# A change to a kernel

A Trainium2 kernel in raw Bass. Each change is traced through the code before it is run; then its result is given, and at the end why.

## The inputs

From the reference program:

~~~python
D_MODEL = 1024
BATCH = 1
SEQ = 256
DEPTH = 1
N_ATTN_HEADS = 8
SUB_HEAD_DIM = 64
V_HEAD_DIM = 2 * SUB_HEAD_DIM
ATTN_WIDTH = N_ATTN_HEADS * V_HEAD_DIM
ROPE_THETA = 10000.0
Q_BLOCK = 128
LAMBDA_BASE = 0.8
LAMBDA_AMP = 0.6
LAMBDA_RATE = 0.3
LRU_WIDTH = 1024
LRU_BLOCKS = 8
LRU_BLOCK_DIM = LRU_WIDTH // LRU_BLOCKS
CONV_WIDTH = 4
CONV_PAD_LEFT = (CONV_WIDTH - 1) // 2
CONV_PAD_RIGHT = CONV_WIDTH - 1 - CONV_PAD_LEFT
LRU_C = 8.0
N_DIRECTIONS = 2
N_GATED_BRANCHES = 2
PROJ_WIDTH = 3 * ATTN_WIDTH + 2 * LRU_WIDTH + N_GATED_BRANCHES * D_MODEL
SPLIT_POINTS = (ATTN_WIDTH, 2 * ATTN_WIDTH, 3 * ATTN_WIDTH,
                3 * ATTN_WIDTH + LRU_WIDTH, 3 * ATTN_WIDTH + 2 * LRU_WIDTH)
N_GROUPS = 4
EXPERTS_PER_GROUP = 4
N_EXPERTS = N_GROUPS * EXPERTS_PER_GROUP
TOP_K_IN_GROUP = 2
EXPERT_HIDDEN = 512
TOKEN_BLOCK = 128
RMS_EPS = 1e-6
DEPTH_2 = 2
HEAD_DIM = 64
N_HEADS = 4
BRANCH_WIDTH = N_HEADS * HEAD_DIM
N_BRANCHES = 4
MLA_Q_RANK = 192
MLA_V_DIM = 64
def setup_inputs(seed=0):
    out = dict(first_inputs(seed))
    for name, value in second_inputs(seed + 1).items():
        if name != "x":
            out[name + "_2"] = value
    return out
def setup_inputs(seed=0):
    import zlib
    import numpy as np
    out = dict(_drawn_inputs(seed))
    spreads = {}
    factors = {'q_norm_gain': 4.316,
     'k_norm_gain': 2.798,
     'lambda_k2': 5.161,
     'lru_ba': 8.0,
     'lru_bi': 5.261,
     'b_group_router': 4.428,
     'b_expert_router': 3.267,
     'mla_q_norm_2': 8.0,
     'mla_kv_norm_2': 8.0,
     'nsa_pos_2': 4.771,
     'nsa_b1_2': 8.0,
     'nsa_b2_2': 8.0,
     'b_merge_2': 8.0}
    for name, (base, spread) in spreads.items():
        noise = np.random.default_rng([zlib.crc32(name.encode()), seed]).standard_normal(out[name].shape)
        drawn = base * np.exp(spread * noise) if base else spread * noise
        out[name] = __import__('jax').numpy.asarray(drawn.astype(out[name].dtype))
    for name, factor in factors.items():
        out[name] = (out[name] * factor).astype(out[name].dtype)
    return out
~~~

## The kernel

This version passes the check below. Parts that the changes do not touch are left out, as marked.

~~~python
import math
from contextlib import ExitStack
import numpy as np
import concourse.bass as bass
from concourse import mybir
P = 128
SEQ = 256
NT = SEQ // P
D = 1024
NC = D // P
PROJ = 7168
HEADS = 8
SUB = 64
VD = 2 * SUB
CONV = 4
EXPERTS = 16
GROUPS = 4
PER_GROUP = EXPERTS // GROUPS
HIDDEN = 512
LAYERS = 2
PROJ2 = 3564
H2 = 4
HD = 64
BW = H2 * HD
MQ, MKV, MN, MR = 192, 128, 64, 32
MQK = MN + MR
CMP_BLOCK, CMP_STRIDE, CMP_HID = 32, 16, 128
N_CMP = (SEQ - CMP_BLOCK) // CMP_STRIDE + 1
NCP = 16
EPS = 1e-6
LAM_INIT = 0.8 - 0.6 * math.exp(-0.3 * 0)
NEG = -1e30
SLOT = 2048
DENSE, SPARSE, MEDIUM = 3, 12, 4
AQ, AK, AV, AG = 0, 256, 512, 768
BCQ, BCKV, BKPE, BG = 1024, 1216, 1344, 1376
CQ, CKC, CKS, CVS, CKW, CVW, CGT, CG = 1632, 1888, 2016, 2080, 2144, 2208, 2272, 2284
DQ, DK, DV, DG = 2540, 2796, 3052, 3308
def param_table():
    widths = [("ident", P), ("g1", NC), ("g2", NC), ("qg", SUB), ("kg", SUB), ("lam", 4 * SUB), ("subln", 1),
              ("conv_w", CONV * NC), ("conv_b", NC), ("ba", 2 * NC), ("bi", 2 * NC), ("lru_lam", 2 * NC),
              ("bg", 2 * NC), ("router_b", 20), ("router_w", NC * 20), ("cos", NT * 32), ("sin", NT * 32),
              ("mcos", NT * 16), ("msin", NT * 16), ("first", GROUPS)]
    return offsets(widths)
def layer_param_table():
    return offsets([("ng", NC), ("mqg", 2), ("mkvg", 1), ("pos", CMP_BLOCK), ("b1", 2), ("w2", 2 * HD), ("b2k", 1),
                    ("b2v", HD), ("bm", 4 * NC)])
def offsets(widths):
    at, table = 0, {}
    for name, n in widths:
        table[name] = (at, n)
        at += n
    return table, at
PARAMS, N_PARAMS = param_table()
LAYER_PARAMS, N_LAYER_PARAMS = layer_param_table()
OWN_DVE, OWN_ACT = 109, 7
MASKS = ["dist", "causal", "count", "strict", "strict_neg"]
SLOPES = [2.0 ** (-8.0 * (i + 1) / 8) for i in range(8)]
SLOPES_A, SLOPES_C = SLOPES[0::2], SLOPES[1::2]
class Own:
    def __init__(self, eng, sem, base=0):
        self.eng, self.sem, self.base, self.n = eng, sem, base, 0
    def done(self, instruction):
        instruction.then_inc(self.sem, 1)
        self.n += 1
        return instruction
    def wait(self):
        if self.n:
            self.eng.wait_ge(self.sem, self.n + self.base)
def two_blocks(nc, w, out, dbg=None):
    f32, f32r = mybir.dt.float32, mybir.dt.float32r
    ALU, ACT, AX = mybir.AluOpType, mybir.ActivationFunctionType, mybir.AxisListType
    ctx = ExitStack()
    with ctx:
        def sb(name, shape, dt=f32):
# ... lines 76 to 82 stand in the diff
        act_hi = sb("act_high", [P, NC, SEQ], f32r)
        act_lo = sb("act_low", [P, NC, SEQ], f32r)
        with nc.sbuf_tensor("mid_scratch", [P, 2 * SLOT], f32) as mid_scratch:
            pass
        mid_hi = sb("mid_high", [P, NC, SEQ], f32r)
        mid_lo = sb("mid_low", [P, NC, SEQ], f32r)
        x_tm = sb("x_tokens", [P, NT, D])
        par = sb("params", [P, N_PARAMS])
        tiny = sb("tiny", [P, 264])
        layer_par = sb("layer_params", [P, N_LAYER_PARAMS])
        extra = sb("extra", [P, 240])
        order_i = sb("expert_order", [P, EXPERTS], mybir.dt.int32)
        place_i = sb("pair_places", [P, SPARSE], mybir.dt.int32)
        with nc.sbuf_tensor("arena", [P, 12 * SLOT], f32) as arena:
            pass
        with ExitStack() as overlay:
            def over(name, n, dt=f32r):
                return overlay.enter_context(nc.sbuf_tensor(name, [P, n], dt))
            over("moe_scratch", 3 * SLOT, f32)
            whi_third, wlo_third = over("weights_high_third", SLOT), over("weights_low_third", SLOT)
            xn_hi, xn_lo = (over(name, SLOT)[:, :].rearrange("p (t n) -> p t n", t=NT) for name in ("xn_high", "xn_low"))
            picked = [[over(f"picked_{half}{b}", SLOT)[:, :].rearrange("p (c t) -> p c t", c=NC)
                       for half in ("high", "low")] for b in range(2)]
        with ExitStack() as overlay:
            over("moe_scratch_again", 7 * SLOT, f32)
            pair_rows = over("pair_rows", 2 * SLOT, f32)[:, :].rearrange("p (t z n) -> p t z n", t=NT, z=2)
        pairs = nc.dram_tensor("pairs", (2 * SEQ, D), f32, kind="Internal").ap()
        psum = ctx.enter_context(nc.psum_tensor("psum", [P, 8 * 512], f32))
        def slot(n, k=1):
            return arena[:, n * SLOT:(n + k) * SLOT]
        def fm(n):
            return slot(n).rearrange("p (c t) -> p c t", c=NC)
        def tm(n):
            return slot(n).rearrange("p (t n) -> p t n", t=NT)
        def prm(name, a=0, b=None):
            at, n = PARAMS[name]
            return par[:, at + a:at + (n if b is None else b)]
        def lpar(name, a=0, b=None):
            at, n = LAYER_PARAMS[name]
            return layer_par[:, at + a:at + (n if b is None else b)]
        def bank(b, n=1):
            return psum[:, b * 512:(b + n) * 512]
        ident = prm("ident")
        tiny_at = [0]
        def small(n):
            a = tiny_at[0]
            tiny_at[0] += n
            assert tiny_at[0] <= 264
            return tiny[:, a:a + n]
        raw_ready = [sem(f"raw_ready{s}") for s in range(RAW_SLOTS + len(MORE_RAW))]
        hi_ready = sem("hi_ready")
        lo_ready = sem("lo_ready")
        tile_used = sem("tile_used")
        branch_added = sem("branch_added")
        block_free = [sem(f"block_free{p}") for p in range(2)]
        par_in = sem("params_in")
        x_in = [sem(f"x_in{t}") for t in range(NT)]
        act_own, dve_own = sem("act_own"), sem("dve_own")
        norm_ss = sem("norm_sums")
        x_rows = sem("x_rows_complete")
        out_rows = sem("first_rows_out")
        eps_set = sem("epsilon_set")
        norm_rt = sem("norm_roots")
        norm_rs = sem("norm_scales")
        src_ready = sem("turn_source")
        turned = sem("turned")
        turned_hi = sem("turned_hi")
        turned_lo = sem("turned_lo")
        conv_ready = sem("conv_ready")
        lru_w_in = sem("lru_weights_in")
        lru_mm = sem("lru_products")
        lru_sig = sem("lru_sigmoids")
        lru_y = sem("lru_exponents")
        lru_ta = sem("lru_decay_and_root")
        lru_ix = sem("lru_gated_input")
        lru_scan = sem("lru_scans")
        lru_sp = sem("lru_softplus")
        y_sum = sem("y_lru_sum")
        mid_hi_ready = sem("mid_high_ready")
        mid_lo_ready = sem("mid_low_ready")
# ... lines 163 to 169 left out
        a_exp = sem("a_exp")
        a_diff = sem("a_diff")
        a_turned = sem("a_turned")
        a_pt = sem("a_pt")
        a_pv = sem("a_pv")
        a_out = sem("a_out")
        qk_squared = sem("qk_squared")
        qk_sums = sem("qk_sums")
        y_gate_halved = sem("gate_bias_halved")
        o_rt = sem("o_roots")
        merged_ready = sem("merged_ready")
        router_split = sem("router_split")
        router_mm = sem("router_products")
        route_exp = sem("route_exchange")
        layer_par_in = sem("layer_vectors_in")
        mask_in, layer_in, gain_in = sem("masks_in"), sem("layer_params_in"), sem("gain_in")
        l_act_own, l_dve_own = sem("layer_act_own"), sem("layer_dve_own")
        prep_pe = sem("prepared_pe")
        prep_act = sem("prepared_act")
        prep_dve = sem("prepared_dve")
        gates_ready = sem("branch_gates")
        bias_halved = sem("merge_bias_halved")
        l_scores = sem("l_scores")
        l_logs = sem("l_logs")
        l_shift = sem("l_shift")
        l_exp = sem("l_exp")
        l_turned = sem("l_turned")
        l_copied = sem("l_copied")
        l_pv = sem("l_pv")
        l_out = sem("l_out")
        out_ready, stored = sem("out_ready"), sem("stored")
        hid_hi = sem("hidden_high")
        up_rows = sem("first_up_rows")
        hid_rows = sem("first_hidden_rows")
        hid_lo = sem("hidden_low")
        counting = sem("count_constants")
        xn_split = sem("xn_split")
        chosen = sem("experts_chosen")
        counted = sem("places_counted")
        ordered = sem("experts_ordered")
        one_hot = sem("one_hot")
        gathered = sem("gathered")
        picked_hi = sem("picked_high")
        picked_lo = sem("picked_low")
        place_mm = sem("place_products")
        placed = sem("places_ready")
        s_silu = sem("sparse_silu")
        s_hid = sem("sparse_hidden")
        s_turn = sem("sparse_turned")
        s_hi = sem("sparse_hidden_high")
        s_lo = sem("sparse_hidden_low")
        s_out = sem("sparse_out")
        scattered = [sem(f"scattered{b}") for b in range(2)]
        pairs_clear = sem("pairs_clear")
        zeroed = sem("pairs_zeroed")
        rows_in = [sem(f"pair_rows_in{t}") for t in range(NT)]
        tiles, blocks = [], []
        def k_major(m, k0, c0, n=512):
            return m[k0:k0 + 512, c0:c0 + n].rearrange("(k p) n -> p k n", p=P)
        def matrix(m, order, n_last=512):
            for j in order:
                n = n_last if j == order[-1] else 512
                for h in range(2):
                    tiles.append((k_major(m, 512 * h, 512 * j, n), n))
        T_IN = 0
        w_in = w["w_in"][0]
        matrix(w_in, [6, 7, 8, 9, 0, 1, 2, 3, 4, 5, 10, 11, 12, 13])
        T_LRUO = len(tiles)
        matrix(w["w_lru_o"][0], [0, 1])
        T_ATTNO = len(tiles)
        matrix(w["w_attn_o"][0], [0, 1])
        T_OUT = len(tiles)
        OUT_ORDER = [(0, 0), (1, 0), (0, 1), (1, 1)]
        tiles += [(k_major(w["w_out"][0], 512 * h, 512 * j), 512) for j, h in OUT_ORDER]
        T_MOE = len(tiles)
        tiles += [(None, 512)] * (6 * EXPERTS)
        T_LAYERS = len(tiles)
        COLUMN_BLOCKS = [0, 1, 5, 6, 4, 2, 3]
        for j in COLUMN_BLOCKS:
            tiles += [(None, min(512, PROJ2 - 512 * j))] * 2
# ... lines 250 to 256 stand in the diff
            at = raw_slot(i)
            return raw[:, at, 0:4 * n] if at < RAW_SLOTS else slot(MORE_RAW[at - RAW_SLOTS])[:, 0:4 * n]
        def raw_landed(eng, i, r=0):
            eng.wait_ge(raw_ready[raw_slot(i)], 16 * (len(earlier_in_slot(i)) + 1) + r * (16 // RAW_SLOTS))
        SMALL_AT, at = [], T_MOE + 32
        for j in range(SPARSE - MEDIUM):
            SMALL_AT.append(at)
            at += 6 + 2 - j % 2
        AMID = [n for j, a in enumerate(SMALL_AT) for n in range(a + 4, a + 6 - j % 2)]
        PLAIN = [n for a, b in zip(SMALL_AT, SMALL_AT[1:] + [at]) for n in range(a, b) if n not in AMID]
        SPLIT = [n for n in range(T_MOE, T_LAYERS) if n not in PLAIN]
        def in_third(i):
            return ring_slot(i) == 2
        def ring_slot(i):
            return SPLIT.index(i) % 3 if T_MOE <= i < T_LAYERS else i % SPLIT_SLOTS
        def before_in_ring(i):
            return SPLIT[SPLIT.index(i) - 3] if T_MOE + 2 < i < T_LAYERS else i - 3 if i == T_MOE + 2 else i - SPLIT_SLOTS
        def hi_tile(i):
            return whi_third[:, :] if in_third(i) else whi[:, ring_slot(i), :]
        def lo_tile(i):
            return wlo_third[:, :] if in_third(i) else wlo[:, ring_slot(i), :]
        def half_at(part, n):
            return slice(1024 * part, 1024 * part + 2 * n)
        def chunk_at(k, n):
            at = 1024 * (k // 2) + k % 2 * n
            return slice(at, at + n)
        def pair(g):
            return bank(2 * (g % 2), 2)
        block = ctx.enter_context(nc.Block())
        def halves_of(n, r=0):
            return 2 * n + r * 2
        def split_halves(n, r=0):
            return halves_of(n - sum(i < n for i in PLAIN), r)
        def load_tile(sp, i, r=0, source=None):
            before = max(earlier_in_slot(i), default=None)
            if before in PLAIN:
                sp.wait_ge(tile_used, halves_of(before + 1))
            elif before is not None:
                sp.wait_ge(lo_ready, split_halves(before + 1, r))
            elif i >= RAW_SLOTS:
                sp.wait_ge(place_mm, 4)
            src, n = source or tiles[i]
            sp.dma_start(raw_tile(i, n).rearrange("p (k n) -> p k n", k=src.shape[1]), src)\
                .then_inc(raw_ready[raw_slot(i)], 16)
        def high(act, i, r=0, parts=(0, 1)):
            n = tiles[i][1]
            raw_landed(act, i, r)
            for part in parts:
                cols = slice(2 * n * part, 2 * n * part + 2 * n)
                if i >= SPLIT_SLOTS:
                    act.wait_ge(tile_used, halves_of(before_in_ring(i), r) + part + 1)
                nc.scalar.activation(hi_tile(i)[:, half_at(part, n)], raw_tile(i, n)[:, cols], ACT.Copy)\
                    .then_inc(hi_ready, 1)
        def low(dve, i, r=0, parts=(0, 1)):
            n = tiles[i][1]
            for part in parts:
                cols = slice(2 * n * part, 2 * n * part + 2 * n)
                dve.wait_ge(hi_ready, split_halves(i, r) + part + 1)
                dve.tensor_tensor(lo_tile(i)[:, half_at(part, n)], raw_tile(i, n)[:, cols],
                                  hi_tile(i)[:, half_at(part, n)].bitcast(f32), ALU.subtract).then_inc(lo_ready, 1)
        def block_read(eng, g):
            eng.wait_ge(block_free[g % 2], g // 2 + 1)
        n_ss, n_rt, n_rs = small(2), small(2), small(2)
        eps, root_of_eps = small(1), small(1)
        xn = tm(11)
        def roots_ready(act):
            act.wait_ge(eps_set, 1)
            nc.scalar.activation(root_of_eps, eps, ACT.Sqrt)
        def norm_act(act, k, t):
            nc.scalar.activation(tm(5)[:, t, :], x_tm[:, t, :], ACT.Square, accum_out=n_ss[:, t:t + 1])\
                .then_inc(norm_ss, 1)
            act.wait_ge(norm_ss, 2 * k + t + 1)
            nc.scalar.activation(n_rt[:, t:t + 1], n_ss[:, t:t + 1], ACT.Sqrt, bias=eps, scale=1.0 / D)\
                .then_inc(norm_rt, 1)
        def scale_dve(dve, k, t):
            dve.wait_ge(norm_rt, 2 * k + t + 1)
            dve.reciprocal(n_rs[:, t:t + 1], n_rt[:, t:t + 1]).then_inc(norm_rs, 1)
            dve.wait_ge(norm_rs, 2 * k + t + 1)
        def norm_dve(dve, k, t):
            scale_dve(dve, k, t)
            dve.tensor_scalar(xn[:, t, :], x_tm[:, t, :], n_rs[:, t:t + 1], None, ALU.mult).then_inc(src_ready, 1)
        def rows_bank(c, t):
            return bank(4 + 2 * t + c // 4)[:, c % 4 * P:(c % 4 + 1) * P]
        def turn_rows_pe(pe, k, src, t):
            pe.wait_ge(src_ready, 2 * k + t + 1)
            if t == 0:
                pe.wait_ge(turned_lo, 4 * k)
            for c in range(NC):
                last = pe.transpose(rows_bank(c, t), src[:, t, c * P:(c + 1) * P], ident)
                if c % 4 == 3:
                    last.then_inc(turned, 1)
        def turn_rows_act(act, k, hi, gain, t):
            for c in range(NC):
                if c % 4 == 0:
                    act.wait_ge(turned, 4 * k + 2 * t + c // 4 + 1)
                last = nc.scalar.activation(hi[:, c, t * P:(t + 1) * P], rows_bank(c, t), ACT.Copy, scale=gain(c))
                if c % 4 == 3:
                    last.then_inc(turned_hi, 1)
        def turn_rows_dve(dve, k, hi, lo, gain, t):
            for c in range(NC):
                if c % 4 == 0:
                    dve.wait_ge(turned_hi, 4 * k + 2 * t + c // 4 + 1)
                cols = slice(t * P, (t + 1) * P)
                last = dve.scalar_tensor_tensor(lo[:, c, cols], rows_bank(c, t), gain(c), hi[:, c, cols].bitcast(f32),
                                                ALU.mult, ALU.subtract)
                if c % 4 == 3:
                    last.then_inc(turned_lo, 1)
        def turn_pe(pe, k, src):
            for t in range(NT):
                turn_late_pe(pe, k, src, t)
        def turn_late_pe(pe, k, src, t):
            pe.wait_ge(src_ready, 2 * k + t + 1)
            if t == 0 and k:
                pe.wait_ge(turned_lo, 4 * k)
            for c in range(NC):
                b, at = c // 2, c % 2 * SEQ + t * P
                last = pe.transpose(bank(4 + b)[:, at:at + P], src[:, t, c * P:(c + 1) * P], ident)
                if t and c % 2:
# ... lines 375 to 393 left out
        def half_ready(pe, i, k, r=0):
            if k % 2 == 0:
                pe.wait_ge(lo_ready, split_halves(i, r) + k // 2 + 1)
# ... lines 397 to 1046 left out
        def gate_at(i):
            return M0 + 6 if i == 0 else M0 + 4 + 6 * i if i < MEDIUM else SMALL_AT[i - MEDIUM]
        def up_at(i):
            return gate_at(i) + 2
        def down_at(i):
# ... lines 1052 to 1054 left out
            return SMALL_AT[j] + 6 - j % 2
# ... lines 1056 to 1064 left out
        AMID_TILES = [[DENSE_TILES[2 + AMID.index(n)] for n in range(a + 4, a + 6 - j % 2)] for j, a in enumerate(SMALL_AT)]
# ... lines 1066 to 1463 left out
        def dense_add(dve, d, n, before):
            g = DB_DOWN[d] + n
            dve.wait_ge(tile_used, halves_of(D_DOWN[d][n] + 1))
            dve.wait_ge(block_free[before % 2], before // 2 + 1)
# ... lines 1468 to 1733 left out
        def moe_sp(sp):
# ... lines 1735 to 1752 left out
            before = None
            for i in range(MEDIUM):
# ... lines 1755 to 1757 left out
                if i:
                    down(down_at(i - 1), before)
                before = e
# ... lines 1761 to 1763 left out
            down(down_at(MEDIUM - 1), before)
# ... lines 1765 to 1811 left out
        TB, BB = T_LAYERS, T_MOE // 2 + 16
# ... lines 1813 to 1871 left out
        def layer_pe(pe, l):
# ... lines 1873 to 1895 left out
            def prepare(kind):
# ... lines 1897 to 1951 left out
                elif kind == "cmp":
# ... lines 1953 to 1962 left out
                    for half in range(2):
                        i = TB + W_CMP + half
                        for n in range(16):
                            if n % 8 == 0:
                                pe.wait_ge(lo_ready, split_halves(i, r) + n // 8 + 1)
# ... lines 1968 to 2263 left out
        def layer_dve(dve, l):
# ... lines 2265 to 2380 left out
                    for h in range(H2):
                        own.done(dve.tensor_tensor_scan(p[:, h, ::-1], mask["strict"][:, t, 0:n][:, ::-1], p[:, h, ::-1],
                                                        0.0, ALU.mult, ALU.add))
                    own.wait()
                    own.done(dve.tensor_tensor(p, s, p, ALU.subtract))
                    own.wait()
                    if t:
                        dve.nop().then_inc(block_free[(BB + D_SCORES) % 2], 1)
                    dve.tensor_tensor(p, p, rows_mask("strict_neg"), ALU.add).then_inc(l_shift, 1)
                    return
                if kind in ("A", "slc", "win"):
                    for h in range(H2):
                        own.done(dve.scalar_tensor_tensor(p[:, h, :], mask["dist"][:, t, 0:n],
                                                          (SLOPES_A if kind == "A" else SLOPES_C)[h], s[:, h, :],
                                                          ALU.mult, ALU.add))
                    if kind == "A":
                        own.wait()
                        own.done(dve.tensor_tensor(p, p, rows_mask("count"), ALU.add))
                elif kind == "B":
                    own.done(dve.tensor_tensor(p, s, rows_mask("causal"), ALU.add))
                else:
                    own.done(dve.tensor_tensor(p, s, c_mask[:, t, :, :], ALU.add))
                own.wait()
                if kind != "cmp":
                    dve.tensor_reduce(l_nb, p, AX.X, ALU.max, negate=True).then_inc(l_shift, 1)
                else:
                    own.done(dve.tensor_reduce(l_nb, p, AX.X, ALU.max, negate=True))
                    own.wait()
                    dve.tensor_scalar(l_nb, l_nb, 1e20, None, ALU.min).then_inc(l_shift, 1)
            def factors(g, kind, t):
                if kind == "D":
                    return None
                dve.wait_ge(l_exp, g + 1 + l * NG)
                if kind == "cmp":
                    own.done(dve.tensor_scalar(l_sum, l_sum, 1e-30, None, ALU.max))
                    own.wait()
                own.done(dve.reciprocal(l_rs, l_sum))
                own.wait()
                if kind in ("A", "B"):
                    return l_rs
                j = ("cmp", "slc", "win").index(kind)
                own.done(dve.tensor_tensor(l_co, l_rs, proj[:, t, CGT + j:CGT + 12:3], ALU.mult))
                own.wait()
                return l_co
            def output(g, kind, t, factor):
                br = {"A": 0, "B": 1, "cmp": 2, "slc": 2, "win": 2, "D": 3}[kind]
                y = y_tm[:, t, BW * br:BW * br + BW]
                y4 = y.rearrange("p (h n) -> p h n", h=4)
                gate = proj[:, t, (AG, BG, CG, DG)[br]:(AG, BG, CG, DG)[br] + BW]
                o = bank(7)[:, 0:BW]
                o4 = o.rearrange("p (h n) -> p h n", h=4)
                dve.wait_ge(l_pv, FIRST_ROUND[g + 1] + l * NR)
                if kind == "D":
                    dve.tensor_tensor(y, o, gate, ALU.mult).then_inc(l_out, 1)
                elif kind in ("A", "B"):
                    own.done(dve.tensor_tensor(y4, o4, bc(factor, [P, 4, HD]), ALU.mult))
                    own.wait()
                    dve.tensor_tensor(y, y, gate, ALU.mult).then_inc(l_out, 1)
                elif kind == "cmp":
                    dve.tensor_tensor(y4, o4, bc(factor, [P, 4, HD]), ALU.mult).then_inc(l_out, 1)
                else:
                    part = probs[g % 2][:, 0, :]
                    own.done(dve.tensor_tensor(part.rearrange("p (h n) -> p h n", h=4), o4,
                                               bc(factor, [P, 4, HD]), ALU.mult))
                    own.wait()
                    if kind == "slc":
                        dve.tensor_tensor(y, y, part, ALU.add).then_inc(l_out, 1)
                    else:
                        own.done(dve.tensor_tensor(y, y, part, ALU.add))
                        own.wait()
                        dve.tensor_tensor(y, y, gate, ALU.mult).then_inc(l_out, 1)
            def begin(g):
                if g >= 2:
                    dve.wait_ge(l_turned, FIRST_ROUND[g - 1] + l * NR)
                    dve.wait_ge(l_out, g - 1 + l * NG)
                arguments(g, *GROUPS_L[g])
            feed(0)
            dve.wait_ge(layer_par_in, 16 + l * 16)
            dve.tensor_scalar(lpar("bm"), lpar("bm"), 0.5, None, ALU.mult).then_inc(bias_halved, 1)
            feed(1)
# ... lines 2461 to 2466 stand in the diff
            silu(0, AG)
            own.wait()
            factor = factors(0, "A", 0)
            begin(1)
            output(0, "A", 0, factor)
            feed(5)
            factor = factors(1, "A", 1)
            feed(6)
            dve.wait_ge(l_out, 1 + l * NG)
            output(1, "A", 1, factor)
            feed(7)
            prepare("D")
            feed(12, (0,))
            begin(2)
            feed(12, (1,))
            begin(3)
            feed(13)
            own.wait()
            output(2, "D", 0, None)
            means()
            dve.wait_ge(gates_ready, 3 + 3 * l)
            silu(1, BG)
            feed(G[0])
            scaled()
            output(3, "D", 1, None)
            feed(G[1])
            for g, (kind, t) in enumerate(GROUPS_L):
                if g < 4:
                    continue
                if PREPARED[g]:
                    prepare(kind)
                    begin(g)
                if (kind, t) == ("B", 0):
                    feed(G[5])
                factor = factors(g, kind, t)
                if g + 1 < NG and not PREPARED[g + 1]:
                    begin(g + 1)
                dve.wait_ge(l_out, g - 1 + l * NG)
                if (kind, t) == ("B", 1):
                    feed(G[6])
                output(g, kind, t, factor)
                if (kind, t) == ("B", 1):
                    feed(G[7])
                if kind != "B":
                    feed(G[g + 4])
            dve.wait_ge(l_out, NG + l * NG)
            dve.nop().then_inc(src_ready, 2)
            turn_dve(dve, k + 1, mid_hi, mid_lo, HALF)
            for half in range(2):
                g = BB + B_BRANCH - 2 + half
                dve.wait_ge(block_free[g % 2], g // 2 + 1 + rb)
            def merged_low(half):
                dve.wait_ge(mid_hi_ready, 2 * l + 4 + half)
                cs4 = slice(4 * half, 4 * half + 4)
                dve.scalar_tensor_tensor(act_lo[:, cs4, :], fm(0)[:, cs4, :], 0.5, act_hi[:, cs4, :].bitcast(f32), ALU.mult,
                                         ALU.subtract).then_inc(mid_lo_ready, 1)
            def add_parts(half):
                g = BB + B_BRANCH + 4 * half + 3
                m = merged_part(half, 0)
                dve.wait_ge(block_free[g % 2], g // 2 + 1 + rb)
                dve.wait_ge(branch_added, half + 1 + 2 * l)
                own.done(dve.tensor_tensor(m, m, merged_part(half, 3), ALU.add))
                own.wait()
                dve.tensor_tensor(m, m, merged_part(half, 1), ALU.add).then_inc(merged_ready, 1)
            for half in range(2):
                for br in range(4):
                    g = BB + B_BRANCH + 4 * half + br
                    gate = gates[:, 2048 * br + 1024 * half:2048 * br + 1024 * half + 1024]
                    dve.wait_ge(tile_used, halves_of(TB + branch_tile(half, br), r) + br % 2 + 1)
                    dve.scalar_tensor_tensor(merged_part(half, br), gate, 1.0, pair(g), ALU.add, ALU.mult)\
                        .then_inc(block_free[g % 2], 1)
                    if br % 2:
                        feed(branch_tile(half, br))
                    if half and br == 0:
                        add_parts(0)
                    if half and br == 1:
                        merged_low(0)
            add_parts(1)
            merged_low(1)
            for n in range(2):
# ... lines 2547 to 2549 left out
            dve.wait_ge(x_rows, 5 + 2 * l)
            if l + 1 < LAYERS:
                norm_dve(dve, l + 3, 0)
                low(dve, TB, r + L_TILES)
            else:
                last_dve(dve, 0)
            dve.wait_ge(tile_used, halves_of(TB + W_OUT + 4, r))
            add_rows(dve, 1)
            free_both(dve, 6 + 2 * l)
            return own
        def merged_part(half, br):
            at = 1024 * half + (0 if br == 0 else 2048 * br)
            return arena[:, at:at + 1024]
        def layer_params(pool, l):
            pool.dma_start(layer_par[:, :], w["layer_params"][bass.ds(l, 1)].rearrange("o k n -> (o k) n"))\
                .then_inc(layer_par_in, 16)
        def layer_pool(pool, l):
            rb = l * (L_BLOCKS // 2)
            for half in range(2):
                for br in (1, 2):
                    g = BB + B_BRANCH + 4 * half + br
                    pool.wait_ge(block_free[g % 2], g // 2 + 1 + rb)
                pool.tensor_tensor(merged_part(half, 1), merged_part(half, 1), merged_part(half, 2), ALU.add)\
                    .then_inc(branch_added, 1)
        def layer_sp(sp, l):
            r = l * L_TILES
            def one(name):
                return w[name][bass.ds(l, 1)]
            def rows4(m, k0, c0, n=512):
                return m[:, k0:k0 + 512, c0:c0 + n].rearrange("o (k p) n -> p (o k) n", p=P), n
            for i in range(W_GATE):
                j = COLUMN_BLOCKS[i // 2]
                load_tile(sp, TB + i, r, rows4(one("w_in_2"), 512 * (i % 2), 512 * j, min(512, PROJ2 - 512 * j)))
            def merge(n):
                m = one("w_merge_2")[:, n // 4]
                load_tile(sp, TB + gate_tile(n), r, rows4(m, 512 * (n % 2), 512 * (n // 2 % 2)))
            for n in range(GATES_FIRST):
                merge(n)
            for half in range(2):
                src = one("nsa_w1")[:, :, SLOT * half:SLOT * half + SLOT].rearrange("o p (k n) -> p (o k) n", k=4)
                load_tile(sp, TB + W_CMP + half, r, (src, 512))
            for n in range(GATES_FIRST, 16):
                merge(n)
            for half in range(2):
                for br in (0, 2):
                    rows = one("w_branch_2")[:, br:br + 2, :, 512 * half:512 * half + 512]
                    load_tile(sp, TB + branch_tile(half, br), r,
                              (rows.rearrange("o b (k p) n -> p (o b k) n", p=P), 512))
            for n, (j, h) in enumerate(OUT_ORDER):
                load_tile(sp, TB + W_OUT + n, r, rows4(one("w_out_2"), 512 * h, 512 * j))
        gain_row = slot(4)[:, 0:D]
        def last_act(act):
            roots_ready(act)
            for t in range(NT):
                act.wait_ge(x_rows, 3 + 2 * LAYERS + t)
                norm_act(act, LAYERS + 2, t)
        def last_dve(dve, t):
            dve.wait_ge(gain_in, 16)
            scale_dve(dve, LAYERS + 2, t)
            dve.scalar_tensor_tensor(xn[:, t, :], x_tm[:, t, :], n_rs[:, t:t + 1], gain_row, ALU.mult, ALU.mult)\
                .then_inc(out_ready, 1)
        def last_sp(sp):
            for t in range(NT):
                sp.wait_ge(out_ready, t + 1)
                sp.dma_start(out[0][t * P:(t + 1) * P, :], xn[:, t, :]).then_inc(stored, 16)
            sp.wait_ge(stored, 16 * NT)
        @block.sync
        def _(sp):
            for t in range(NT):
                sp.dma_start(x_tm[:, t, :], w["x"][0][t * P:(t + 1) * P, :]).then_inc(x_in[t], 16)
            for i in range(T_MOE):
                load_tile(sp, i)
            moe_sp(sp)
            for l in range(LAYERS):
                layer_sp(sp, l)
            last_sp(sp)
        @block.gpsimd
        def _(pool):
            pool.wait_ge(lo_ready, halves_of(2))
            layer_params(pool, 0)
# ... lines 2630 to 2635 stand in the diff
                    pool.wait_ge(block_free[g % 2], g // 2 + 1 + l * (L_BLOCKS // 2))
                flat = "o k n -> (o k) n"
                up = w["mla_w_uq_2"][bass.ds(l, 1)]
                pool.dma_start(uq[:, 0, :], up[:, 0:P].rearrange(flat)).then_inc(layer_in, 16)
                pool.dma_start(uq[0:MQ - P, 1, :], up[:, P:MQ].rearrange(flat)).then_inc(layer_in, 16)
                pool.dma_start(ukv, w["mla_w_ukv_2"][bass.ds(l, 1)].rearrange(flat)).then_inc(layer_in, 16)
                if l + 1 < LAYERS:
                    for g in (BB + B_BRANCH - 2, BB + B_BRANCH - 1):
                        pool.wait_ge(block_free[g % 2], g // 2 + 1 + l * (L_BLOCKS // 2))
                    layer_params(pool, l + 1)
                layer_pool(pool, l)
            pool.wait_ge(mid_lo_ready, 2 * LAYERS + 3)
            pool.dma_start(gain_row, w["final_gain"]).then_inc(gain_in, 16)
        @block.tensor
        def _(pe):
            first_pe(pe)
            moe_pe(pe)
            for l in range(LAYERS):
                layer_pe(pe, l)
        @block.vector
# ... lines 2656 to 2662 stand in the diff
            last_dve(dve, 1)
        @block.scalar
        def _(act):
            act.dma_start(par[:, :], w["params"]).then_inc(par_in, 16)
            first_act(act)
            moe_act(act)
            for l in range(LAYERS):
                own = layer_act(act, l)
                assert own.n == OWN_ACT, own.n
            last_act(act)
DEVICE = ["x", "w_in", "lru_wa", "lru_wi", "w_lru_o", "w_attn_o", "w_out", "w_expert_gate", "w_expert_up",
          "w_expert_down", "w_in_2", "mla_w_uq_2", "mla_w_ukv_2", "w_branch_2", "w_merge_2", "w_out_2"]
def rotary(dim):
    pos = np.arange(SEQ, dtype=np.float32)
    inv = np.float32(10000.0) ** (-np.arange(0, dim, 2, dtype=np.float32) / np.float32(dim))
    ang = (pos[:, None] * inv[None, :]).astype(np.float32)
    lay = lambda a: a.reshape(NT, P, dim // 2).transpose(1, 0, 2).reshape(P, -1).astype(np.float32)
    return lay(np.cos(ang)), lay(np.sin(ang))
def masks():
    t, k = np.arange(SEQ)[:, None], np.arange(SEQ)[None, :]
    d = t - k
    count = (d <= 128).astype(int) + ((d % 4 == 0) & (d <= 512)) + ((d % 16 == 0) & (d <= 2048))
    seen = (d >= 0) & (count > 0)
    all_masks = [
        np.where(d >= 0, -d, NEG), np.where(d >= 0, 0.0, NEG),
        np.where(seen, np.log(np.maximum(count, 1)), NEG),
        (d > 0).astype(float), np.where(d > 0, 0.0, NEG),
    ]
    m = np.stack(all_masks).astype(np.float32)
    return np.ascontiguousarray(m.reshape(5, NT, P, SEQ).transpose(2, 0, 1, 3))
def cmp_masks():
    t = np.arange(SEQ)[:, None]
    end = (np.arange(NCP) * CMP_STRIDE + CMP_BLOCK - 1)[None, :]
    d = t - end
    ok = (d >= 0) & (np.arange(NCP)[None, :] < N_CMP)
    m = np.stack([np.where(ok, -s * d, NEG) for s in SLOPES_C]).astype(np.float32)
    return np.ascontiguousarray(m.reshape(H2, NT, P, NCP).transpose(2, 1, 0, 3))
def pack(inputs):
    cols = lambda a: np.ascontiguousarray(np.asarray(a).reshape(-1, P).T)
    rows = lambda a: np.tile(np.asarray(a).reshape(1, -1), (P, 1))
    cos, sin = rotary(SUB)
    mcos, msin = rotary(MR)
    i = inputs
    parts = {
        "ident": np.eye(P, dtype=np.float32), "g1": cols(i["norm1_gain"]), "g2": cols(i["norm2_gain"]),
        "qg": rows(i["q_norm_gain"]), "kg": rows(i["k_norm_gain"]),
        "lam": rows(np.concatenate([np.asarray(i[n]).ravel() for n in ("lambda_q1", "lambda_k1", "lambda_q2",
                                                                       "lambda_k2")])),
        "subln": cols(i["attn_subln_gain"]), "conv_w": cols(i["conv_w"]), "conv_b": cols(i["conv_b"]),
        "ba": cols(i["lru_ba"]), "bi": cols(i["lru_bi"]), "lru_lam": cols(i["lru_lambda"]),
        "bg": cols(i["b_gates"]),
        "router_b": rows(np.concatenate([np.asarray(i["b_group_router"]).ravel(),
                                         np.asarray(i["b_expert_router"]).ravel()])),
        "router_w": np.concatenate([np.asarray(i["w_group_router"])[0], np.asarray(i["w_expert_router"])[0]], axis=1)
                      .reshape(NC, P, 20).transpose(1, 0, 2).reshape(P, -1),
        "cos": cos, "sin": sin, "mcos": mcos, "msin": msin,
        "first": rows(np.arange(GROUPS, 0, -1).astype(np.float32)),
    }
    return beside([parts[n] for n in PARAMS])
def beside(parts):
    return np.ascontiguousarray(np.concatenate(parts, axis=1), dtype=np.float32)
def pack_layer(i, l):
    cols = lambda a: np.ascontiguousarray(np.asarray(a).reshape(-1, P).T)
    rows = lambda a: np.tile(np.asarray(a).reshape(1, -1), (P, 1))
    mq = np.zeros((P, 2), np.float32)
    g = np.asarray(i["mla_q_norm_2"])[l]
    mq[:, 0], mq[:MQ - P, 1] = g[:P], g[P:]
    b2k = np.zeros((P, 1), np.float32)
    b2k[:HD, 0] = np.asarray(i["nsa_b2_2"])[l, 0]
    parts = {
        "ng": cols(np.asarray(i["norm_g_2"])[l]), "mqg": mq, "mkvg": cols(np.asarray(i["mla_kv_norm_2"])[l]),
        "pos": np.asarray(i["nsa_pos_2"])[l].transpose(0, 2, 1).reshape(P, CMP_BLOCK),
        "b1": cols(np.asarray(i["nsa_b1_2"])[l]),
        "w2": np.asarray(i["nsa_w2_2"])[l].transpose(1, 0, 2).reshape(P, -1), "b2k": b2k,
        "b2v": rows(np.asarray(i["nsa_b2_2"])[l, 1]), "bm": cols(np.asarray(i["b_merge_2"])[l]),
    }
    return beside([parts[n] for n in LAYER_PARAMS])
def kernel(**inputs):
    import concourse.bacc as bacc
    from concourse.bass_utils import run_bass_kernel_spmd
# ... lines 2743 to 2747 left out
    arrays.update(params=pack(inputs), masks=masks(), cmp_masks=cmp_masks(),
                  final_gain=np.tile(np.asarray(inputs["final_norm_g_2"]).reshape(1, -1), (P, 1)))
# ... lines 2750 to 2755 left out
~~~

## The check

Each version is built for the chip and then run in the instruction-level simulator with its race detector on. The run must end, and the outputs must be finite and agree with the reference within bounds. A version can fail by a data race, a semaphore race, a deadlock, NaN or inf, wrong values, a read of memory that it has not written, or a refusal by the build. The simulator fills memory that was never written with NaN and refuses most reads of bytes that still belong to an earlier tile.

## Change 1, to the kernel above

~~~diff
--- before.py
+++ after.py
@@ -76,7 +76,7 @@
             return ctx.enter_context(nc.sbuf_tensor(name, shape, dt))
         def sem(name):
             return ctx.enter_context(nc.semaphore(name))
-        RAW_SLOTS, MORE_RAW, SPLIT_SLOTS = 4, (5, 6, 9, 10), 2
+        RAW_SLOTS, MORE_RAW, SPLIT_SLOTS = 4, (9, 10, 5, 6), 2
         raw = sb("weights_raw", [P, RAW_SLOTS, SLOT])
         whi = sb("weights_high", [P, SPLIT_SLOTS, SLOT], f32r)
         wlo = sb("weights_low", [P, SPLIT_SLOTS, SLOT], f32r)
@@ -250,7 +250,7 @@
         tiles += [(None, 512)] * 28
         def raw_slot(i):
             n = i - SMALL_AT[0]
-            return n % (RAW_SLOTS + len(MORE_RAW)) if 0 <= n < T_LAYERS - 4 - SMALL_AT[0] else i % RAW_SLOTS
+            return n % (RAW_SLOTS + len(MORE_RAW)) if 0 <= n < T_LAYERS - SMALL_AT[0] else i % RAW_SLOTS
         def earlier_in_slot(i):
             return [n for n in range(i) if raw_slot(n) == raw_slot(i)]
         def raw_tile(i, n=512):
@@ -2461,6 +2461,8 @@
             feed(2)
             take_keys("A", 1)
             feed(3)
+            if l == 0:
+                dve.wait_ge(mask_in, 32)
             begin(0)
             feed(4)
             dve.wait_ge(gates_ready, 1 + 3 * l)
@@ -2630,6 +2632,7 @@
             pool.dma_start(extra[:, 0:128], w["cmp_masks"].rearrange("p t h n -> p (t h n)")).then_inc(mask_in, 16)
             clear_pairs(pool)
             moe_pool(pool)
+            pool.wait_ge(lo_ready, split_halves(T_LAYERS - 2))
             pool.dma_start(mask_all, w["masks"].rearrange("p m t k -> p (m t k)")).then_inc(mask_in, 16)
             for l in range(LAYERS):
                 for g in (BB - 2, BB - 1):
@@ -2656,7 +2659,6 @@
         def _(dve):
             own = first_dve(dve)
             moe_dve(dve, own)
-            dve.wait_ge(mask_in, 32)
             for l in range(LAYERS):
                 own = layer_dve(dve, l)
                 assert own.n == OWN_DVE, own.n
~~~

### Trace

1. The hunks in order.
- `MORE_RAW` becomes (9, 10, 5, 6): raw slots 4 to 7 name arena slots 9, 10, 5, 6.
- `raw_slot`: the eight-slot rule now runs up to `T_LAYERS`, so the last four MoE tiles move.
- `layer_dve`: a `mask_in` wait of 32 before `begin(0)`, for layer 0.
- gpsimd: a `lo_ready` wait before the mask DMA.
- vector: the `mask_in` wait before the layer loop is removed.

2. Constants. `w_in` gives 28 tiles and three matrices 4 each, so `T_MOE` = 40 and `T_LAYERS` = 40 + 96 = 136. `SMALL_AT` starts at 72, steps 8, 7, 8, 7, ... and runs 72, 80, 87, 95, 102, 110, 117, 125, ending at 132. `AMID` has 12 tiles and `PLAIN` 48. The last small expert has gate 125, 126; up 127, 128; AMID 129; down 130, 131.

3. The order swap. Tiles 76 to 79 are the first in slots 4 to 7. They have no earlier tile, so each waits `place_mm` 4, whichever arena slot it has. Arena 5 and 6 hold `xn_hi`, `xn_lo`; 9 and 10 hold `picked[1]`. Does 76 now reach `picked[1]` too early? Previously 78 went there under the same wait, and 76 and 77 add no other wait; the readers' lines are left out. Nothing printed makes the swap worse.

4. The last MoE tiles. Previously 132 to 135 used raw slots 0 to 3. Now n = 60..63 gives slots 4 to 7, arena 9, 10, 5, 6. They are split tiles, as they are not in `PLAIN`. Their predecessors are n = 52..55, tiles 124 to 127, and `load_tile` waits on those. The landing count `len(earlier_in_slot(i)) + 1` follows the same function, so it agrees.

5. The mask DMA. The pool waits `split_halves(134)` = 2·(134 − 48) = 172, the lows of tiles through 133, which occupy arena 9 and 10. The place of `mask_all` is left out; its 2560 floats need two slots, which matches that wait. Can DVE wait for the mask while pool waits for DVE? The lows of 132 and 133 precede the layer, so no cycle shows. The masks are first used by `begin(0)`, after the new wait. This closes on the printed lines.

6. Arena 5 as a raw slot: `norm_act` writes `tm(5)`. Could it overwrite tile 134 before its low? The norm reads the completed x rows, to which the last dense products contribute, but the precise wait is left out. No fault is shown.

7. Layer 0 loads. Tile 136 has slot 0; its predecessor is now n = 56, tile 128, in `PLAIN`, so the wait is `tile_used` ≥ 258. Tile 137 follows 129 (split), 138 follows 130 and 139 follows 131, both plain. In layer 0 those are the true previous occupants, so this is correct.

8. Layer 1 loads. `layer_sp` issues 14 + 16 + 2 + 4 + 4 = 40 tiles per layer, 136 to 175, so r is 40 for layer 1. The same `load_tile(sp, TB + i, r, ...)` runs with before = 128. Does its wait carry r? The plain branch is `sp.wait_ge(tile_used, halves_of(before + 1))`, without r: 258 again, long met. The true previous occupant of slot 0 is layer 0's tile 172. In the old code before was 132, and `split_halves(133, 40)` stood exactly for tile 172's low.

9. Tile 137 in layer 1: `split_halves(130, 40)` = 2·(130 − 46) + 80 = 248. The occupant, tile 173, needs 2·(134 − 48) + 80 = 252. The value 248 is only tile 171's low, which sp already waited for when it issued 175. Tiles 138 and 139 wait 262 and 264 on `tile_used`, with no r.

10. Consequence. After issuing 175 into raw slot 3, sp issues 136 to 139 of layer 1 with no effective wait. These DMAs write raw slots 0 to 3 while layer 0's W_OUT tiles 172 to 175 are landing or unread by `high` and `low`. For slot 3, two DMAs to the same bytes are in flight together; the Trainium skill says DMAs through the same engine or queue are not ordered. They also share `raw_ready[3]`, so its count can be met by either.

11. Weighing. The overwrite of layer 0's output weights is certain on any schedule, since sp has nothing left to wait for. The unordered writes and the reads by ScalarE and VectorE form a data race; the shared semaphore's ambiguity accompanies it, and wrong values would follow later. The forecast is a data race on `weights_raw` at the start of layer 1's loads.

Verdict before the run: it fails with a data race (chance of passing: 5 in 100).

### Result

The version failed with a data race.

~~~text
RaceCondition: Single-core race (core 0)
WRITE(weights_raw) without proper synchronization with prior op READ(weights_raw) which is Activation instruction #670, but this WRITE is only synchronized with Activation instructions through #669. The current op is SDMA packets on HWDGE queue of SP (qSPDynamicHW) engines 0,1,2,3,4,5,6,7,8,9,10,11,12,13,14,15 (#178 on engine 0).
Prior Instruction I-12401 : ACT Activation wait:S[tile_used]>=341 out=[dt.float32r@weights_high_set:[[4096, 128], [1, 1024]]] in=[dt.float32@weights_raw_set:[[8192, 128], [1, 1024]], 0, 1, 0] func=ActivationFunctionType.Copy  update:S[hi_ready]++1
Current Instruction I-745 :  SP DMACopy wait:S[tile_used]>=258 out=[dt.float32@weights_raw_set:[[8192, 128], [512, 4], [1, 512]]] in=[dt.float32@in_w_in_2_set+3649536:[[3564, 128], [456192, 4], [1, 512]]] queue=qSPDynamicHW mode=Copy oob_is_err=True cce_op=AluOpType.bypass single_packet=False ant_dge_precooked=True  update:S[raw_ready0]+=16
~~~

## Trying a fix

Steps 8 to 10 found it: SP's wait `tile_used` ≥ 258 lets layer 1's tile 136 overwrite `weights_raw` before ACT instruction #670, tile 172's first half, reads it. With r, the predecessor must be `i - RAW_SLOTS`; mending `load_tile` covers tiles 136 to 139 and keeps the moved tiles.

~~~diff
--- before.py
+++ after.py
@@ -289,5 +289,5 @@
             return halves_of(n - sum(i < n for i in PLAIN), r)
         def load_tile(sp, i, r=0, source=None):
-            before = max(earlier_in_slot(i), default=None)
+            before = i - RAW_SLOTS if r else max(earlier_in_slot(i), default=None)
             if before in PLAIN:
                 sp.wait_ge(tile_used, halves_of(before + 1))
~~~

Layer 1's tiles 136 to 139 now wait `lo_ready` ≥ 250, 252, 254 and 256, the lows of layer 0's tiles 172 to 175. These are the waits from before the change, so no deadlock is expected. Later tiles keep predecessor i − 4, and landing counts already add ten loads per slot. The remaining risk is a hidden arena or mask fault; layer 0 reached its output weights without one, so a pass is likely. Chance of passing: 90 in 100.

The patched version passed the check.

The pass confirms that the race is gone and that no arena or mask fault hid behind it in the simulator; the patched version was not run on a chip. The patch cures the fault: layer 1's refills wait for the true last occupants of raw slots 0 to 3, with no more order than needed. No part of the change is given up: the arena swap, the moved tiles and the later mask wait all stand.

## Why change 1 failed

The deciding rule comes from the code and the message: a refill must wait for its slot's last reader. Before the change, layer 1's tiles 136 to 139 had the split tiles 132 to 135 as predecessors, so `split_halves(before + 1, r)` carried the layer's offset. A chip would likely be harmed, as the Trainium skill's page "Trainium Architecture — The Big Picture" calls unsynchronized access to the same memory a hazard.

The trace in hindsight. The forecast was right, and by the real cause. Step 8 decided it, with 258 "without r" against the old wait for tile 172's low. Step 9's 248 against 252 and step 10's extent over four slots also recount correctly.

Step 11 overclaims: "The overwrite of layer 0's output weights is certain on any schedule". What is certain is the missing order; whether the bytes change before the read depends on timing. The same limit holds for step 10's "are landing or unread" and "are in flight together": the code allows both and forces neither.

Steps 3, 5 and 6 rested partly on left-out lines. Step 5's "This closes on the printed lines" was therefore too strong, since it says itself that the place of `mask_all` is left out. The patched version passed with the arena swap and the moved mask waits intact, which settles those doubts for the simulator.

The shared count of `raw_ready[3]` in step 10 is also gone in the patched version: tile 139 waits `split_halves(136, 40)` = 256, the low of tile 175, so that tile's load has landed before the next one is issued.

To carry over. When a change to slot assignment alters which tile precedes a refill, recompute the refill's wait for each repetition of the loop, and check that it covers the last read of the slot's true last occupant, which may belong to the previous repetition. A repetition offset added to the wrong predecessor is not enough, as tile 137's 248 shows.
